# A change to a kernel

A Trainium2 kernel in raw Bass. Each change is traced through the code before it is run; then its result is given, and at the end why.

## The inputs

From the reference program:

~~~python
D_MODEL = 1024
BATCH = 1
SEQ = 512
DEPTH = 1
HEAD_DIM = 64
ROPE_THETA = 10000.0
RMS_EPS = 1e-6
NEG_INF = -1e30
Q_BLOCK = 64
A_HEADS = 8
IDX_HEADS = 8
IDX_DIM = 32
DSA_TOPK_MAX = 256
B_HEADS = 8
B_KV_HEADS = 2
B_GROUP = B_HEADS // B_KV_HEADS
CMP_LEN = 32
CMP_STRIDE = 16
CMP_HIDDEN = 128
SLC_LEN = 64
SLC_TOPN = 16
WINDOW = 512
N_GROUPS = 4
EXPERTS_PER_GROUP = 8
N_EXPERTS = N_GROUPS * EXPERTS_PER_GROUP
TOP_K_INNER = 2
D_EXPERT = 256
MOE_BLOCK = 256
IN_SPLITS = (A_HEADS * HEAD_DIM, HEAD_DIM, HEAD_DIM, IDX_HEADS * IDX_DIM, IDX_DIM, IDX_HEADS,
             B_HEADS * HEAD_DIM, 6 * B_KV_HEADS * HEAD_DIM, 3 * B_HEADS, D_MODEL, D_MODEL)
IN_WIDTH = sum(IN_SPLITS)
SPLIT_POINTS = tuple(int(v) for v in np.cumsum(IN_SPLITS)[:-1])
N_HEADS = 8
QK_NOPE_DIM = 128
QK_ROPE_DIM = 64
V_HEAD_DIM = 128
Q_LORA_RANK = 3 * D_MODEL // 8
KV_LORA_RANK = D_MODEL // 4
Q_BLOCK_2 = 128
CONV_CHANNELS = D_MODEL
CONV_WIDTH = 31
D_FF = 4 * D_MODEL
N_BRANCHES = 2
def setup_inputs(seed=0):
    out = dict(first_inputs(seed))
    for name, value in second_inputs(seed + 1).items():
        if name != "x":
            out[name + "_2"] = value
    for name, value in third_inputs(seed + 2).items():
        if name != "x":
            out[name + "_3"] = value
    return out
def setup_inputs(seed=0):
    import zlib
    import numpy as np
    out = dict(_drawn_inputs(seed))
    spreads = {}
    factors = {'b_group': 8.0, 'fox_bf_3': 4.84}
    for name, (base, spread) in spreads.items():
        noise = np.random.default_rng([zlib.crc32(name.encode()), seed]).standard_normal(out[name].shape)
        drawn = base * np.exp(spread * noise) if base else spread * noise
        out[name] = jnp.asarray(drawn.astype(out[name].dtype))
    for name, factor in factors.items():
        out[name] = (out[name] * factor).astype(out[name].dtype)
    return out
~~~

## The kernel

This version passes the check below. Parts that the changes do not touch are left out, as marked.

~~~python
from collections import deque
from contextlib import ExitStack
import numpy as np
import concourse.bass as bass
from concourse import mybir
ALU = mybir.AluOpType
ACT = mybir.ActivationFunctionType
F32 = mybir.dt.float32
F32R = mybir.dt.float32r
U32 = mybir.dt.uint32
I32 = mybir.dt.int32
AX = mybir.AxisListType.X
# ... lines 13 to 73 left out
class Signal:
    def __init__(self, sem):
        self.sem, self.n, self.at = sem, 0, {}
    def __call__(self, key):
        return self.sem, self.at.get(key, 0)
# ... lines 79 to 87 left out
class Lane:
    def __init__(self, engine, own, ends, name):
        self.go, self.own, self.ends, self.name = engine, own, ends, name
        self.passed, self.last, self.tile = {}, None, 0
    def wait_ge(self, sem, val):
        if val and self.passed.get(sem, 0) < val:
            self.passed[sem] = val
            self.go.wait_ge(sem, val)
    def inc(self, signal, key=None, by=1):
        signal.n += by
        if key is not None:
            assert signal.at.get(key, signal.n) == signal.n, key
            signal.at[key] = signal.n
        self.last = (signal.sem, signal.n)
        return signal.sem, by
    def end(self, stage):
        self.ends[stage, self.name] = self.last
    def ended(self, stage, name):
        return self.ends.get((stage, name)) or (self.own.sem, 0)
class Slab:
    def __init__(self, slot, pieces, before):
        self.slot, self.pieces, self.before, self.freed, self.also = slot, pieces, before, None, []
# ... lines 110 to 114 left out
def build(nc, a, out):
    with ExitStack() as ctx:
# ... lines 117 to 163 left out
        ev, hi, own_a = signal("s_ev"), signal("s_hi"), signal("s_act")
        dv, lo, own_v = signal("s_dv"), signal("s_lo"), signal("s_dve")
        pl = signal("s_pl")
# ... lines 167 to 182 left out
        def vcol(name, k):
            return vec[:, VCOL[name] + k:VCOL[name] + k + 1]
# ... lines 185 to 209 left out
        def stream(slot, w, cols, K=8, ring=(0, 1, 2)):
            s, v = columns(slot, w, cols, K)
            first = len(tiles)
            for c in range(0, sum(m for _, m in cols), P):
                tile(s, v[:, :, c:min(c + P, v.shape[2])], K, ring)
            slabs[s].freed = (lo, ("lo", len(tiles) - 1))
            return list(range(first, len(tiles)))
# ... lines 217 to 219 left out
        def act_hi(e, upto):
            while e.tile <= min(upto, e.tile_end):
# ... lines 222 to 227 left out
        def dve_lo(e, upto):
            while e.tile <= min(upto, e.tile_end):
# ... lines 230 to 255 left out
        def idle_products(e, bank, n):
            o = CCOL["cm"][0]
            for _ in range(n):
# ... lines 259 to 278 left out
            e.go.tensor_tensor(N.acc[:], N.acc[:], N.square(k)[:], ALU.add).then_inc(*e.inc(dv, (N.tag, "add", k)))
        def pe_sum(e, N):
            e.wait_ge(*dv((N.tag, "add", N.K - 1)))
            products_at(e, [(N.bank[:, i:i + 1], N.acc[:, P * i:P * i + P], ones[:, 0:1]) for i in range(NT)], (N.tag, "sum"))
        def act_root(e, N):
            e.wait_ge(*mm((N.tag, "sum")))
            e.wait_ge(*dv("eps"))
            e.go.activation(N.root, N.bank[:, 0:NT], ACT.Sqrt, bias=eps, scale=1.0 / N.n).then_inc(*e.inc(ev, (N.tag, "root")))
# ... lines 287 to 289 left out
        def pe_spread(e, N):
            e.wait_ge(*dv((N.tag, "recip")))
            items = []
            for i in range(NT):
                c = N.root[:, i:i + 1]
                items.append((N.bank[:, P * i:P * i + P], bass.AP(tensor=c.tensor, offset=c.offset, ap=[c.ap[0], [0, P]]), ident))
# ... lines 296 to 301 left out
        def dve_diagonal(e, N):
# ... lines 303 to 308 left out
            e.go.tensor_reduce(N.root, four(N.acc[:]), AX, ALU.add).then_inc(*e.inc(dv, (N.tag, "sum")))
        def act_root_of(e, N):
            e.wait_ge(*dv((N.tag, "sum")))
            e.go.activation(N.root, N.root, ACT.Sqrt, bias=eps, scale=1.0 / N.n).then_inc(*e.inc(ev, (N.tag, "root")))
# ... lines 313 to 375 left out
        otok = [room(512) for _ in range(4)]
        work = [room(512) for _ in range(2)]
# ... lines 378 to 392 left out
        first = [(sA[m // 2], wA[m // 2], P * (m % 2), P, None, "rope", qa[:, m, :]) for m in range(4)]
        first += [(sD, wD, 0, P, None, "copy", kcr), (sD, wD, 128, P, None, "copy", vcr)]
        first += [(sD, wD, 256, P, None, "rope", ksl)]
        first += [(sD, wD, 384, P, i, "copy", vsl[:, i, :]) for i in range(NT)]
        first += [(sB, wB, 0, P, None, "rope", ka)]
        first += [(sB, wB, 192 + P * m, P, None, "rope32", qi[:, m, :]) for m in range(2)]
        first += [(sB, wB, 128, 64, i, "copy", va[:, i, :]) for i in range(NT)]
        G_Q = len(first)
        first += [(sC, wC, P * m, P, None, "both", qbr[:, m, :]) for m in range(4)]
        first += [(sE, wE, 288, P, None, "rope32", ki), (sE, wE, 0, P, None, "rope", kwi)]
        first += [(sE, wE, 128, 160, i, "gates", vwi[:, i, :]) for i in range(NT)]
        NG = len(first)
        G_KC, G_VC, G_VSL = 4, 5, 10
        turned_ = [g for g in range(NG) if first[g][5] in ("rope", "rope32", "both")]
        nth = {g: r for r, g in enumerate(turned_)}
        split_t = {}
        for g in range(1, NG):
            if first[g][4] is None:
                tile(first[g][0], first[g][1][:, :, first[g][2]:first[g][2] + P], 8, (3, 4))
# ... lines 412 to 428 left out
        def raw_of(g):
            m = g - G_Q
            return qbn[:, m, :] if first[g][5] == "both" else tm[nth[g] % 4][:]
# ... lines 432 to 442 left out
        def p1_act(e):
# ... lines 444 to 453 left out
            for g in range(NG):
                kind, dst, b = first[g][5], first[g][6], ps[g % 4]
# ... lines 456 to 460 left out
                n = first[g][3] if first[g][4] is not None else 512
                if kind == "gates":
                    i = first[g][4]
# ... lines 464 to 466 left out
                elif kind in ("rope", "both"):
                    f = -0.125 if g < 4 or kind == "both" else 1.0
                    r = nth[g]
                    e.go.activation(dst, b[:], ACT.Copy, scale=f).then_inc(*e.inc(own_a))
                    e.wait_ge(*dv(("sw", r - 3) if r >= 3 else ("h1", 7)))
                    for q in range(4):
                        to, of = 32 * q, 32 * (q ^ 1)
                        e.go.activation(ps[5 + r % 3][to:to + 32, :], b[of:of + 32, :], ACT.Copy, scale=f if q % 2 else -f
# ... lines 475 to 496 left out
        def p1_dve(e):
# ... lines 498 to 507 left out
            for k in range(8):
                e.go.scalar_tensor_tensor(out=h[:, k, :], in0=x[:, k, :], scalar=vcol("norm_mix", k), in1=n1.bank[:],
# ... lines 510 to 521 left out
            def rope(g):
                r, dst = nth[g], first[g][6]
                narrow = first[g][5] == "rope32"
# ... lines 525 to 530 left out
                if first[g][5] == "both" and r >= 4:
# ... lines 532 to 549 left out
        def p1_pe(e):
# ... lines 551 to 560 left out
            for g in range(NG):
                s, w, c, n, i, _, _ = first[g]
# ... lines 563 to 575 left out
                if g and first[g - 1][5] == "rope32":
# ... lines 577 to 651 left out
        for i in range(NT):
            units1.append(("c", i, 0))
# ... lines 654 to 669 left out
        for t in range(LAST):
# ... lines 671 to 676 left out
            if scores_at(t):
                i, hh = scores_at(t)
                turn_keys.append(("sc", 8 * (i - 1) + hh))
                taken1["sc", 8 * (i - 1) + hh] = (ev, ("relu", 8 * (i - 1) + hh))
            if t in turn_at:
                turn_keys.append(("turn", *turn_at[t]))
# ... lines 683 to 694 left out
        for j in (0, 1):
            slabs[tiles[gate_t[2 * j]][0]].also.append(slabs[sC].freed)
        gates1 = ([h[:, m, :] for m in range(8)] + [kcr, vcr] + [tabs[:, j, :] for j in range(4)] + [qi[:, j, :] for j in range(2)])
        gate_at = {}
        for m in range(16):
            for part, t in enumerate(((0, 0, 1), (3, 4, 5))[m] if m < 2 else [6 * m - 5 + 2 * s for s in range(3)]):
                gate_at.setdefault(t, []).append((m, part))
        def gate_ends(t):
            return [m for m, part in gate_at.get(t, []) if part == 2]
# ... lines 704 to 726 left out
        def att1_pe(e):
# ... lines 728 to 746 left out
            for t in range(LAST):
# ... lines 748 to 751 left out
                for m, part in gate_at.get(t, []):
# ... lines 753 to 816 left out
        def att1_act(e):
            e.tile_end = gate_t[15]
            e.wait_ge(*dv(("roped", len(turned_) - 1)))
            for t in range(LAST):
                if t < NU:
# ... lines 822 to 826 left out
                    if kind == "c":
                        e.go.activation(sv_of(t), sv_of(t), ACT.Exp, scale=-1.0).then_inc(*e.inc(ev, ("exp", t)))
                    else:
                        e.go.activation(tm[t % 4][:, 0:n], scores1.bank(("u", t))[:, 0:n], ACT.Exp, bias=M[:, hh:hh + 1], scale=-1.0,
# ... lines 831 to 848 left out
        def att1_dve(e):
            e.tile_end = gate_t[15]
            side = side0 = sel = None
            for t in range(LAST):
                if t < NU:
# ... lines 854 to 868 left out
                    else:
# ... lines 870 to 872 left out
                        e.go.tensor_tensor_reduce(out=b[:, 0:n], in0=b[:, 0:n], in1=mask, scale=1.0, scalar=3e38, op0=ALU.add,
# ... lines 874 to 876 left out
                if t < NU and ni < NT:
# ... lines 878 to 888 left out
                    elif st == 8:
# ... lines 890 to 904 left out
                if 0 <= t - 1 < NU and units1[t - 1][0] == "c":
# ... lines 906 to 909 left out
                    e.go.tensor_reduce(S[:, 0:8], sv, AX, ALU.add).then_inc(*e.inc(dv, ("sum", 4 * i)))
# ... lines 911 to 917 left out
                if t in fin_at:
# ... lines 919 to 934 left out
                    elif br == 3:
# ... lines 936 to 940 left out
        class Merge:
            def __init__(self, tag, gate, gcol, yw, src, high, low, done, free, dst, add, rot, bias=None, lead=0):
# ... lines 943 to 946 left out
                for c in range(2):
                    held.append((columns(next(rot), gate, [(gcol + 512 * c, 512)]), columns(next(rot), yw, [(512 * c, 512)])))
                self.order = [("gate", m) for m in range(lead)]
                for m in range(8):
                    self.order += [("gate", m + lead)] if m + lead < 8 else []
                    self.order.append(("wy", m))
                for what, m in self.order:
# ... lines 954 to 956 left out
                    mine.append(len(tiles) - 1)
                    if m % 4 == 3:
                        slabs[sw_].freed = (lo, ("lo", mine[-1]))
        def merge_pe(e, M, src, then=None, banks=None, begun=0):
            for what, m in M.order:
                if what == "gate":
                    if m >= 3:
                        e.wait_ge(*ev((M.tag, "sig", m - 3)))
                    elif banks is not None:
# ... lines 966 to 971 left out
                elif banks is not None:
# ... lines 973 to 976 left out
        def merge_act(e, M, ready=None, then=None):
            for n, (what, m) in enumerate(M.order):
# ... lines 979 to 993 left out
                elif then is not None:
                    then(m)
        def merge_dve(e, M, then=None, between=None):
            for n, (what, m) in enumerate(M.order):
# ... lines 998 to 1012 left out
                if M.bias:
                    i = e.go.scalar_tensor_tensor(out=d, in0=b, scalar=vcol(M.bias, m), in1=g, op0=ALU.add, op1=ALU.mult)
# ... lines 1015 to 1034 left out
        def rotate(*slots_):
            while True:
# ... lines 1037 to 1039 left out
        for j, (c, w_) in enumerate(((0, "w_br_a"), (0, "w_br_b"), (1, "w_br_a"), (1, "w_br_b"))):
            yE_s.append(columns(4 + j, a[w_], [(512 * c, 512)], 4))
            if j >= 2:
                slabs[yE_s[-1][0]].also.append((dv, ("fin", 15)))
        for j in range(16):
# ... lines 1045 to 1047 left out
            yE_t.append(len(tiles) - 1)
# ... lines 1049 to 1087 left out
        def grown(e, k):
            e.go.activation(h[:, k, :], x[:, k, :], ACT.Copy, scale=vcol("norm_ffn", k)).then_inc(*e.inc(ev, ("h2", k)))
        def mixE_dve(e):
# ... lines 1091 to 1103 left out
            for m in range(8):
# ... lines 1105 to 1107 left out
                e.go.tensor_scalar(lw[:, m, :], lw[:, m, :], vcol("norm_ffn", m), None, ALU.mult).then_inc(*e.inc(dv, ("lw", m)))
# ... lines 1109 to 1153 left out
        c4 = [room(4) for _ in range(8)]
# ... lines 1155 to 1164 left out
        rowb = [room(1024) for _ in range(2)]
        xg = [room(1024) for _ in range(2)]
        xgT = [room(8, P) for _ in range(2)]
# ... lines 1168 to 1170 left out
        assert room.top <= 9216, room.top
# ... lines 1172 to 1195 left out
        def route_pe(e):
# ... lines 1197 to 1210 left out
            products_at(e, [(ps[7][:, i:i + 1], n2.acc[:, P * i:P * i + P], ones[:, 0:1]) for i in range(NT)], ("n2", "sum"))
# ... lines 1212 to 1216 left out
            def spread_columns(bank, v, key):
                items = []
                for i in range(NT):
                    c = v[:, i:i + 1]
                    items.append((bank[:, P * i:P * i + P], bass.AP(tensor=c.tensor, offset=c.offset, ap=[c.ap[0], [0, P]]), ident))
# ... lines 1222 to 1228 left out
        def route_act(e):
            e.wait_ge(*mm("logits"))
            e.go.activation(lgT[0:36, :], ps[6][0:36, :], ACT.Copy).then_inc(*e.inc(ev, "lgT"))
            e.wait_ge(*mm(("n2", "sum")))
            e.wait_ge(*dv("eps"))
            e.go.activation(r2, ps[7][:, 0:4], ACT.Sqrt, bias=eps, scale=1.0 / D).then_inc(*e.inc(ev, ("n2", "root")))
            grown(e, 7)
            e.wait_ge(*dv(("n2", "recip")))
            for i in range(NT):
                for c in range(2):
                    e.wait_ge(*tp(("row", i, c)))
                    e.go.activation(rowb[i][:, 512 * c:512 * c + 512], ps[row_nth[i, c] % 4][:], ACT.Copy, scale=r2[:, i:i + 1]
# ... lines 1241 to 1366 left out
        moe_w = [[None, None] for _ in range(2 * NB)]
# ... lines 1368 to 1380 left out
        def more_sp(e):
            for h_ in range(2 * NMAIN, 2 * NB):
# ... lines 1383 to 1385 left out
                for j, _ in moe_w[h_]:
# ... lines 1387 to 1537 left out
        def if_more(e, v, body, mine, last=None):
# ... lines 1539 to 1562 left out
        def back_act(e):
            def square(n, k0, k1):
                for k in range(k0, k1):
                    e.go.activation(squares[n][:, k, :], x[:, k, :], ACT.Square, scale=(1.0, vcol("norm_final", k))[n]
# ... lines 1567 to 1570 left out
            for k in range(8):
                e.wait_ge(*dv(("xm", NMAIN - 1, k)))
                e.go.activation(hpV[0][:, k, :], x[:, k, :], ACT.Copy, scale=gain34[:, k:k + 1]).then_inc(*e.inc(ev, ("hpV", k)))
# ... lines 1574 to 1581 left out
            e.wait_ge(*mm(("n4", "sum")))
            e.go.activation(roots[1], n4.bank[:, 0:NT], ACT.Copy, scale=1.0 / D).then_inc(*e.inc(ev, "mean4"))
# ... lines 1584 to 1586 left out
        def back_dve(e):
# ... lines 1588 to 1595 left out
            e.conv = e.inputs = 0
# ... lines 1597 to 1610 left out
            e.go.memset(ureg[:, :, 0:30], 0.0).then_inc(*e.inc(dv, "pad2"))
# ... lines 1612 to 1624 left out
        cv, oT = room(8, 512), room(8, 512)
        room.top += 4096
        hb2 = [[room(512) for _ in range(4)] for _ in range(2)]
        cq, ckv = room(3, 512), room(2, 512)
        room.top = ARENA - 2 * 542 - 248
        cw, ureg = room(8, 31), room(2, 542)
# ... lines 1631 to 1642 left out
        def head_weights(j):
            v = slots[8 + j][:, 0:2304].rearrange("p (k n) -> p k n", k=3)
            pieces = []
            for k in range(3):
                src = a["w_uq_2"][P * k:P * k + P, 768 * j:768 * j + 768].rearrange("p (h d) -> p h d", h=4)
                pieces.append((v[:, k, 0:512].rearrange("p (h d) -> p h d", h=4), src[:, :, 0:128]))
                pieces.append((v[:, k, 512:768].rearrange("p (h d) -> p h d", h=4), src[:, :, 128:192]))
            uq.append((slab(8 + j, pieces), v))
# ... lines 1651 to 1657 left out
        for t in fill_t[6:]:
            low_on_pool.add(t)
            slabs[tiles[t][0]].freed = (pl, ("lo", t))
        K1 = len(slabs)
        for s in range(K0, K1):
            if slabs[s].before is None:
                slabs[s].also.append(MOE_END)
# ... lines 1665 to 1671 left out
        def filled(j):
            return (dv if j % 2 else ev)(("fill", j))
        def p2_sp(e):
            e.wait_ge(*MOE_END[0](MOE_END[1]))
            e.go.dma_start(cw, a["conv2T"]).then_inc(*e.inc(in_cw, "cw", 16))
        def p2_pe(e):
# ... lines 1678 to 1719 left out
            for j in range(2, P2_FILL):
                e.wait_ge(*dv(("p2", j)))
                pe_tile(e, fill_t[j], ps[j][:], hpN, (lambda k: pl(("hpN", k))) if j == 2 else None)
# ... lines 1723 to 1750 left out
        def fill_act(e, j):
            if j % 2 == 0:
                e.wait_ge(*mm(("tile", fill_t[j])))
                e.wait_ge(*dv(("fill", j - 1)))
                if j == 0:
                    e.wait_ge(*dv(("scaled", 0)))
                e.go.activation(sig_of(j)[:], fill_bank(j)[:], ACT.Tanh, scale=0.5).then_inc(*e.inc(ev, ("fill", j)))
            act_hi(e, fill_t[j] + 2)
        def fill_dve(e, j):
            m = j // 2
            if j < 2:
                e.wait_ge(*mm(("tile", fill_t[j])))
# ... lines 1763 to 1786 stand in the diff
                        e.go.tensor_scalar(cw, cw, 0.5, None, ALU.mult).then_inc(*e.inc(dv, "cw"))
# ... lines 1788 to 1805 stand in the diff
                                          op1=ALU.mult).then_inc(*e.inc(dv, (tag, k)))
        def p2_pool(e):
            for k in range(8):
                e.wait_ge(*ev(("hpN", k)))
                e.go.tensor_tensor(hpN[1][:, k, :], hpn_u(k)[:], hpN[0][:, k, :].bitcast(F32), ALU.subtract).then_inc(*e.inc(pl, ("hpN", k)))
        def p2_dve(e):
            def take(g):
                e.wait_ge(*mm(("tile", qk_t[g])))
                e.go.tensor_tensor(qk_dst[g], ps[g][:], r34[:], ALU.mult).then_inc(*e.inc(dv, ("p2", g)))
            def norm(k0, k1):
                for k in range(k0, k1):
                    e.wait_ge(*pl(("hpN", k - 2)))
# ... lines 1818 to 1844 left out
            e.go.tensor_tensor(ps[4][:], ps[4][:], sin64, ALU.mult).then_inc(*e.inc(own_v))
            e.go.tensor_tensor(tm[7][:], tm[7][:], cos64, ALU.mult).then_inc(*e.inc(own_v))
            e.wait_ge(*e.last)
            for h_ in range(2):
                e.go.tensor_tensor(half(kr[h_], 64 * h_), half(tm[7], 64 * h_), half(ps[4], 64 * h_), ALU.add
                                   ).then_inc(*e.inc(dv, "kr" if h_ else None))
            e.wait_ge(*dv("pad2"))
            e.wait_ge(*ev("r3row"))
            for j in range(P2_FILL):
                fill_dve(e, j)
# ... lines 1855 to 1861 stand in the diff
        MIDWAY, ENDING = {1: "kn", 0: "vv"}, {3: "qr", 2: "qn"}
        fill_end = [FILL2 * (j + 1) // (16 - P2_FILL) for j in range(16 - P2_FILL)]
        def dealt(t):
            for j, end in enumerate(fill_end):
                if t < end:
                    first = fill_end[j - 1] if j else 0
                    return 24 * j + 24 * max(t + 1 - first, 0) // (end - first)
# ... lines 1869 to 1874 stand in the diff
                if r == 0:
                    e.wait_ge(*(pl if fill_t[j] in low_on_pool else lo)(("lo", fill_t[j])))
                    if j > P2_FILL:
                        e.wait_ge(*filled(j - 1))
                p, k, w_ = pair_of(fill_t[j]), r // 3, r % 3
                i = e.go.matmul(ps[5][:], p[w_ // 2][:, k, :], hpN[w_ % 2][:, k, :], start=r == 0, stop=r == 23)
                if r == 23:
                    i.then_inc(*e.inc(mm, ("tile", fill_t[j])))
                e.fill += 1
        def roped_pair(hh):
            return hb2[hh // 2 % 2][1]
        def head2_pe(e, hh, part):
# ... lines 1887 to 1894 left out
            elif part == "qn":
# ... lines 1896 to 1898 left out
            elif part == "kn":
# ... lines 1900 to 1909 left out
        def head2_act(e, hh, part):
# ... lines 1911 to 1915 left out
            if part == "qr":
                e.wait_ge(*mm(("s2", 4 * (hh - 3) + 3)))
                e.go.activation(roped_pair(hh), ps[3][:], ACT.Copy, scale=-SC2).then_inc(*e.inc(own_a))
                e.wait_ge(*(dv(("qr", hh - 2)) if hh else dv("kr")))
                for q in range(4):
                    to, of = 32 * q, 32 * (q ^ 1)
                    e.go.activation(tm[7][to:to + 32, :], ps[3][of:of + 32, :], ACT.Copy, scale=-SC2 if q % 2 else SC2
                                    ).then_inc(*e.inc(ev if q == 3 else own_a, ("qr", hh) if q == 3 else None))
            elif part == "qn":
                e.wait_ge(*mm(("s2", last)))
                e.go.activation(qn, ps[3][:], ACT.Copy, scale=-SC2).then_inc(*e.inc(ev, ("qn", hh)))
            elif part == "kn":
# ... lines 1928 to 1939 left out
        def att2_pe(e):
            e.fill = 0
# ... lines 1942 to 1952 left out
            for t in range(STEPS2):
# ... lines 1954 to 1971 left out
                if 0 <= t - 2 < NU2:
# ... lines 1973 to 1976 left out
                    e.wait_ge(*pl(("dg2", t - 2)))
# ... lines 1978 to 1980 left out
                if 0 <= t - 3 < NU2:
# ... lines 1982 to 1985 left out
                    e.wait_ge(*ev(("oT", hh - 1)))
# ... lines 1987 to 1991 left out
        def att2_act(e):
            for part in ("qr", "qn", "kn", "vv"):
                head2_act(e, 0, part)
            for t in range(STEPS2):
                ahead = units2[t][0] + 1 if t < NU2 and units2[t][0] < 7 else None
                if t < NU2:
                    hh, i = units2[t]
                    s, m, n = tm[t % 4], sm[t % 12], P * (i + 1)
                    e.wait_ge(*dv(("mx2", t, "two")))
                    e.wait_ge(*tp(("t2", t - 4)))
                    e.go.activation(s[:, 0:n], ps[t % 2][:, 0:n], ACT.Exp, bias=m[:, 0:1], scale=-1.0, accum_out=m[:, 2:3]
                                    ).then_inc(*e.inc(ev, ("e2", t)))
                if 0 <= t - 2 < NU2:
                    i, p = units2[t - 2][1], tm[4 + (t - 2) % 2]
                    e.wait_ge(*mm(("o2", t - 4)))
                    e.wait_ge(*dv(("x3", 7)))
                    turns2.take(e, ("t2", t - 2), p[:, 0:P * (i + 1)], turns2.bank(("t2", t - 2))[:, 0:P * (i + 1)])
                if 0 <= t - 3 < NU2 and units2[t - 3][1] == 0:
                    hh = units2[t - 3][0]
                    e.wait_ge(*mm(("o2", t - 3)))
                    e.go.activation(oT[:, hh, :], ps[4][:], ACT.Copy).then_inc(*e.inc(ev, ("oT", hh)))
                if ahead is not None and units2[t][1] in MIDWAY:
                    head2_act(e, ahead, MIDWAY[units2[t][1]])
                for j in fills_at(t):
# ... lines 2016 to 2021 stand in the diff
                if t == NU2 + 1:
                    act_hi(e, mN[0].tiles[1])
        def att2_pool(e):
            for t in range(STEPS2):
                if 0 <= t - 1 < NU2:
                    e.wait_ge(*dv(("rc2", t - 1)))
                    e.wait_ge(*tp(("t2", t - 3)))
                    e.go.tensor_scalar(dg[(t - 1) % 2], ident, sm[(t - 1) % 12][:, 3:4], None, ALU.mult).then_inc(*e.inc(pl, ("dg2", t - 1)))
                for j in fills_at(t):
                    if j + 2 < 16:
                        u = fill_t[j + 2]
# ... lines 2033 to 2038 stand in the diff
                e.go.scalar_tensor_tensor(out=x[:, k, :], in0=x[:, k, :], scalar=vcol("norm_final", k), in1=r3row[:],
                                          op0=ALU.mult, op1=ALU.mult).then_inc(*e.inc(dv, ("x3", k)))
            for t in range(STEPS2):
                if 0 <= t - 1 < NU2:
                    m = sm[(t - 1) % 12]
                    e.wait_ge(*ev(("e2", t - 1)))
                    e.go.reciprocal(m[:, 3:4], m[:, 2:3]).then_inc(*e.inc(dv, ("rc2", t - 1)))
                if t < NU2:
                    hh, i = units2[t]
                    b, m, n = ps[t % 2], sm[t % 12], P * (i + 1)
                    e.wait_ge(*mm(("s2", t)))
                    e.go.tensor_tensor_reduce(out=b[:, 0:n], in0=b[:, 0:n], in1=cm(i), scale=1.0, scalar=3e38, op0=ALU.add,
# ... lines 2051 to 2058 left out
                conv_dve(e, CONV2)
                for j in fills_at(t):
                    fill_dve(e, j)
        n_ln = Norm("nln", 8, D, tm[4], tm[5:7], roots[0], ps[7])
        def ln_pe(e, m):
            if m == 3:
                e.wait_ge(*dv(("qr", 7)))
                e.wait_ge(*pl(("cvadd", 7)))
                products(e, ps[6][:], [(ones, tm[7][:])], "cvsum")
            if m == 5:
                e.wait_ge(*ev(("vv", 7)))
                pe_sum(e, n_ln)
            if m == 6:
                pe_spread(e, n_ln)
# ... lines 2073 to 2079 stand in the diff
        def ln_act(e, m):
            if m == 4:
                for k in range(8):
                    e.wait_ge(*dv(("cv0", k)))
                    act_square(e, n_ln, k, cv[:, k, :])
            if m == 5:
                act_root(e, n_ln)
            if m == 7:
                for k in range(8):
                    e.wait_ge(*dv(("cvn", k)))
                    e.go.activation(cv[:, k, :], cv[:, k, :], ACT.Silu, bias=vcol("conv_ln_b_2", k)).then_inc(*e.inc(ev, ("cvs", k)))
        def last_taps(e, n):
            conv_dve(e, 8 if n < 8 else len(taps2))
        def ln_dve(e, m):
            if m == 4:
# ... lines 2095 to 2098 left out
                for k in range(8):
                    e.go.tensor_tensor(cv[:, k, :], cv[:, k, :], tm[3][:], ALU.subtract).then_inc(*e.inc(dv, ("cv0", k)))
# ... lines 2101 to 2105 left out
            if m == 6:
                dve_row(e, n_ln)
                scaled(e, n_ln, cv, cv, "conv_ln_g_2", "cvn")
        merged2 = at("merged2", 144 * KB, [P, 8, 512])
        mo = oT
# ... lines 2111 to 2114 left out
        mN = [Merge("mNa", w2, 2752, a["w_o_attn_2"], oT, hiN, at("oT_lo", 96 * KB, [P, 8, 512], F32R), lambda k: ev(("oT", k)),
                    [(mm, ("o2", NU2 - 1))], merged2, False, rot, lead=2)]
        mN.append(Merge("mNb", w2, 3776, a["w_pw2_2"], cv, hiN, at("cv_lo", 80 * KB, [P, 8, 512], F32R), lambda k: ev(("cvs", k)),
                        [(mm, ("tile", mN[0].wy[7]))], merged2, True, rot, "b_pw2_2", lead=1))
        oN = [t for c in range(2) for t in stream(next(rot), a["w_out_2"], [(512 * c, 512)])]
        slabs[N_FIRST].also.append((mm, ("qn", 7)))
        slabs[N_FIRST + 1].also += [(mm, ("s2", NU2 - 1)), (mm, ("qn", 7)), (pl, ("lo", fill_t[15]))]
# ... lines 2122 to 2124 left out
        def mixN_act(e):
# ... lines 2126 to 2136 left out
            for m in range(8):
                e.wait_ge(*pl(("x6", m)))
                e.go.activation(hpN[0][:, m, :], x[:, m, :], ACT.Copy, scale=vcol("norm_mlp_pre_2", m)).then_inc(*e.inc(ev, ("hpF", m)))
            act_root_of(e, n7)
        def add_norm(e, N, src, gain, tag, then):
            dve_recip(e, N)
            dve_row(e, N)
            for k in range(8):
                e.go.scalar_tensor_tensor(out=src[:, k, :], in0=src[:, k, :], scalar=vcol(gain, k), in1=N.bank[:], op0=ALU.mult,
# ... lines 2146 to 2150 left out
        def add_pool(e, src, tag):
            for k in range(8):
                e.wait_ge(*dv((tag, "part", k)))
                e.go.tensor_tensor(x[:, k, :], x[:, k, :], src[:, k, :], ALU.add).then_inc(*e.inc(pl, (tag, k)))
        def norm_split_dve(e, N, gain, hp, tag, bufs, then=None):
# ... lines 2156 to 2159 left out
            for k in range(8):
                e.wait_ge(*dv((tag, k - len(bufs))))
                e.go.scalar_tensor_tensor(out=bufs[k % len(bufs)][:], in0=x[:, k, :], scalar=vcol(gain, k), in1=N.bank[:], op0=ALU.mult,
# ... lines 2163 to 2174 left out
        def mixN_dve(e):
# ... lines 2176 to 2183 left out
            def low(k):
                e.wait_ge(*ev(("hpF", k)))
                e.go.scalar_tensor_tensor(out=hpN[1][:, k, :], in0=x[:, k, :], scalar=vcol("norm_mlp_pre_2", k),
# ... lines 2187 to 2190 left out
        def mixN_pe(e):
            banks = [ev(("e2", NU2 - 2)), ev(("e2", NU2 - 1)), turns2.taken(("t2", NU2 - 1)), ev(("vv", 7)), ev(("oT", 7)), filled(15)]
# ... lines 2193 to 2209 left out
        yF = cv
# ... lines 2211 to 2222 left out
        def ffn_pe(e):
            def first_k(k):
                e.wait_ge(*pl(("x6", k)))
# ... lines 2226 to 2251 left out
        def ffn_act(e):
# ... lines 2253 to 2281 left out
            for k in range(8):
                e.wait_ge(*pl(("x8", k)))
                e.go.activation(hpU[0][:, k, :], x[:, k, :], ACT.Copy, scale=vcol("norm_g_3", k)).then_inc(*e.inc(ev, ("hpU", k)))
            act_root_of(e, n9)
        def ffn_dve(e):
# ... lines 2287 to 2320 left out
            def lowU(k):
                e.wait_ge(*ev(("hpU", k)))
                e.go.scalar_tensor_tensor(out=hpU[1][:, k, :], in0=x[:, k, :], scalar=vcol("norm_g_3", k),
# ... lines 2324 to 2338 left out
        raws = [room(515) for _ in range(2)]
        ig, aM, Am = (room(512) for _ in range(3))
# ... lines 2341 to 2350 left out
        for hh in range(4):
            ml_t.append(stream(next(rot), w3, [(256 * hh, 256), (1024 + 256 * hh, 256)])
# ... lines 2353 to 2358 left out
        for hh in range(8):
            fox_t.append(stream(next(rot), w3, [(5128 + 1024 * q + P * hh, P) for q in range(4)]))
        SP_ = len(slabs)
        m3.append(Merge("m3b", w3, 12304, a["w_branch_3"][1], y3, hi3, lo3, lambda k: dv(("take", ("F", "ot", 4 * k + 3))),
                        [(mm, ("F", "o", 31)), (dv, ("take", ("F", "ot", 31)))], merged3, True, rot, lead=1))
        for g in range(4):
            pool_t.append(stream(next(rot), w3, [(9232 + 256 * g, 256), (10256 + 256 * g, 256)]))
        m3.append(Merge("m3c", w3, 13328, a["w_branch_3"][2], y3, hi3, lo3, lambda k: dv(("yP", k)),
# ... lines 2367 to 2374 left out
        def gates_pe(e):
# ... lines 2376 to 2387 left out
            for k in range(8):
                e.wait_ge(*pl(("x8", k)))
# ... lines 2390 to 2398 left out
        def gates_act(e):
            e_ = tm[1]
            def tap0(q):
                e.wait_ge(*dv(("M", "ev", q, 0)))
                e.go.activation(hb3[1][:, q, :], raws[q % 2][:, 0:512], ACT.Copy, scale=conv3[:, channel(0, q), 0:1]
# ... lines 2404 to 2415 left out
            e.go.activation(e_[0:12, :], e_[0:12, :], ACT.Exp, scale=-1.0).then_inc(*e.inc(own_a))
# ... lines 2417 to 2426 left out
            e.go.activation(ig[0:4, :], ig[0:4, :], ACT.Exp, scale=-1.0).then_inc(*e.inc(ev, "floor"))
# ... lines 2428 to 2432 left out
            for q in range(4):
                b = hb3[1][:, q, :]
                e.wait_ge(*dv(("M", "cv", 0, q)))
# ... lines 2436 to 2438 left out
        def conv3_dve(e, hh, q):
            r, o, ch = raws[q % 2], hb3[(hh + 1) % 2][:, q, :], channel(hh, q)
            e.wait_ge(*ev(("M", "tap0", q, hh)))
            for k in range(1, 4):
                if k > 1:
                    e.wait_ge(*e.last)
                e.go.scalar_tensor_tensor(out=o, in0=r[:, k:k + 512], scalar=conv3[:, ch, k:k + 1], in1=o, op0=ALU.mult,
                                          op1=ALU.add).then_inc(*e.inc(dv if k == 3 else own_v, ("M", "cv", hh, q) if k == 3 else None))
        def take0(e, q):
            e.wait_ge(*mm(("tile", ml_t[0][q])))
            dst = tm[7][:]
            if q < 4:
                e.wait_ge(*dv(("M", "cv", 0, q - 2)))
                dst = raws[q % 2][:, 3:515]
            e.go.tensor_tensor(dst, SM.bank(q, 0)[:], r9[:], ALU.mult).then_inc(*e.inc(dv, ("M", "ev", q, 0)))
        def gates_pool(e):
            for k in range(8):
                e.wait_ge(*ev(("hp3", k)))
                e.go.tensor_tensor(hp3[1][:, k, :], tm[4 + k % 3][:], hp3[0][:, k, :].bitcast(F32), ALU.subtract
                                   ).then_inc(*e.inc(pl, ("hp3", k)))
        def gates_dve(e):
# ... lines 2460 to 2463 left out
            def norm(k0, k1):
                for k in range(k0, k1):
                    e.wait_ge(*pl(("hp3", k - 3)))
                    g.scalar_tensor_tensor(out=tm[4 + k % 3][:], in0=x[:, k, :], scalar=vcol("norm_g_3", k), in1=r9[:], op0=ALU.mult,
# ... lines 2468 to 2525 left out
        class Stage3:
            def __init__(self, tag, plan, n, units, lag):
                self.tag, self.units, self.lag = tag, units, lag
                keys, self.nth, self.evicted = [], {}, []
                for t in range(-1, n):
                    if 0 <= t - 2 < units:
                        keys.append((tag, "t", t - 2))
                    if 0 <= t - lag < units:
                        keys.append((tag, "ot", t - lag))
                    for q, hh in plan[t]:
                        if q in ("v0", "v1", "v"):
                            keys.append((tag, q, hh))
                        else:
                            self.nth[q, hh] = len(self.evicted)
                            self.evicted.append((tag, "ev", q, hh))
# ... lines 2541 to 2571 left out
        def ml_pe(e):
# ... lines 2573 to 2576 left out
            for t in range(-1, NM):
# ... lines 2578 to 2604 left out
                for q, hh in plan_m[t]:
# ... lines 2606 to 2618 left out
                    else:
# ... lines 2620 to 2622 left out
                        if q == 0 and hh < 2:
                            arrived = row9 if hh == 0 else lambda k: pl(("hp3", k))
# ... lines 2625 to 2628 left out
        def ml_take(e, key, mine):
# ... lines 2630 to 2637 left out
            elif key[1] == "ot":
# ... lines 2639 to 2644 left out
        def ml_act(e):
            def exp(t):
                if 0 <= t < 16:
# ... lines 2648 to 2650 left out
                    e.go.activation(w[:, 0:n], w[:, 0:n], ACT.Exp, bias=cols3[:, i, hh:hh + 1], scale=-1.0).then_inc(*e.inc(ev, ("M", "e", t)))
            def silu(hh, m):
                b = hb3[(hh + 1) % 2][:, m, :]
                e.wait_ge(*dv(("M", "cv", hh, m)))
                e.go.activation(b, b, ACT.Silu).then_inc(*e.inc(ev, ("M", "silu", hh, m)))
            for t in range(-1, NM):
# ... lines 2657 to 2669 left out
                for q, hh in plan_m[t]:
# ... lines 2671 to 2683 left out
                    if q < 4:
                        r, o, ch = raws[q % 2], hb3[(hh + 1) % 2][:, q, :], channel(hh, q)
                        e.wait_ge(*dv(("M", "cv", hh, q - 2) if q >= 2 else ("M", "cv", hh - 1, q + 2)))
# ... lines 2687 to 2689 left out
                        e.go.activation(o, r[:, 0:512], ACT.Copy, scale=conv3[:, ch, 0:1]).then_inc(*e.inc(ev, ("M", "tap0", q, hh)))
# ... lines 2691 to 2698 left out
        def ml_dve(e):
# ... lines 2700 to 2707 left out
            for t in range(-1, NM):
# ... lines 2709 to 2742 left out
                for q, hh in plan_m[t]:
                    if q in ("v0", "v1"):
                        ml_take(e, ("M", q, hh), True)
                    elif q == "row":
                        if hh == 0:
                            gates_dve2(e)
                    elif hh:
# ... lines 2750 to 2772 left out
        def gz_dve(e):
# ... lines 2774 to 2776 left out
            for j, t in enumerate(gz_t):
# ... lines 2778 to 2780 left out
                if j % 4 < 2:
                    i = e.go.scalar_tensor_tensor(out=y3[:, k, :], in0=y3[:, k, :], scalar=vcol("ml_norm_g_3", k), in1=tm[j % 3][:],
# ... lines 2783 to 2792 left out
        fb = [room(4, 512) for _ in range(2)]
        fg = [room(512) for _ in range(3)]
# ... lines 2795 to 2850 left out
        def fox_take(e, key, mine):
# ... lines 2852 to 2859 left out
            elif key[1] == "ot":
# ... lines 2861 to 2869 left out
        def fox_act(e):
            for t in range(-1, NF):
                if 0 <= t < 32:
# ... lines 2873 to 2875 left out
                    e.go.activation(w[:, 0:n], w[:, 0:n], ACT.Exp, bias=m[:, 0:1], scale=-1.0, accum_out=m[:, 2:3]).then_inc(*e.inc(ev, ("F", "e", t)))
                if 0 <= t - 2 < 32:
                    fox_take(e, ("F", "t", t - 2), False)
                for q, hh in plan_f[t]:
# ... lines 2880 to 2891 left out
                    if q == 0:
                        i_ = e.go.activation(buf[:, 0, :], b[:], ACT.Copy, scale=-128 ** -0.5)
                    elif q == 1:
                        i_ = e.go.activation(buf[:, 1, :], b[:], ACT.Copy)
                    elif q == 2:
# ... lines 2897 to 2902 left out
        def fox_dve(e):
# ... lines 2904 to 2911 left out
            for t in range(-1, NF):
                if 0 <= t < 32:
# ... lines 2914 to 2917 left out
                    e.go.tensor_tensor_reduce(out=w[:, 0:n], in0=ps[t % 2][:, 0:n], in1=w[:, 0:n], scale=1.0, scalar=3e38, op0=ALU.add,
# ... lines 2919 to 2933 left out
                for q, hh in plan_f[t]:
                    if q == "v":
                        fox_take(e, ("F", "v", hh), True)
                    elif q != "row":
# ... lines 2938 to 2978 left out
        def pool_dve(e):
            def out_(g):
                for m in range(2):
# ... lines 2982 to 2984 left out
                    e.go.scalar_tensor_tensor(out=y3[:, k, :], in0=ps[3 + k % 3][:], scalar=vcol("pool_scale_3", k), in1=tm[k % 4][:],
# ... lines 2986 to 3054 left out
        def load_slabs(e, upto):
            while e.tile < upto:
# ... lines 3057 to 3170 left out
        with nc.Block() as block:
            @block.sync
            def _(e):
                sp_program(Lane(e, own_s, ends, "sp"))
            @block.tensor
            def _(e):
                pe_program(Lane(e, own_t, ends, "pe"))
            @block.scalar
            def _(e):
                act_program(Lane(e, own_a, ends, "act"))
            @block.vector
            def _(e):
                dve_program(Lane(e, own_v, ends, "dve"))
            @block.gpsimd
            def _(e):
# ... lines 3186 to 3189 left out
def kernel(**inputs):
# ... lines 3191 to 3194 left out
    x = {k: _np.asarray(v) for k, v in inputs.items()}
# ... lines 3196 to 3223 left out
~~~

## The check

Each version is built for the chip and then run in the instruction-level simulator with its race detector on. The run must end, and the outputs must be finite and agree with the reference within bounds. A version can fail by a data race, a semaphore race, a deadlock, NaN or inf, wrong values, a read of memory that it has not written, or a refusal by the build. The simulator fills memory that was never written with NaN and refuses most reads of bytes that still belong to an earlier tile.

## Change 1, to the kernel above

~~~diff
--- before.py
+++ after.py
@@ -1763,24 +1763,30 @@
                 e.go.tensor_tensor(fill_bank(j)[:], fill_bank(j)[:], r34[:], ALU.mult).then_inc(*e.inc(dv, ("scaled", j)))
             dve_lo(e, fill_t[j] + 2)
             if j % 2:
-                while e.conv < 32 * (m - 1):
+                while e.conv < tap_start[max(m - 1, 0)]:
                     conv_dve(e, 1)
                 e.wait_ge(*ev(("fill", j - 1)))
                 e.wait_ge(*mm(("tile", fill_t[j])))
                 e.wait_ge(*dv(("cv", m - 2, 30)))
+                e.wait_ge(*ev(("cx", m - 2, SHARED - 1)))
                 if j == 1:
                     e.wait_ge(*dv(("scaled", 1)))
                 e.go.scalar_tensor_tensor(out=ureg[:, m % 2, 30:542], in0=sig_of(j)[:], scalar=1.0, in1=fill_bank(j)[:], op0=ALU.add,
                                           op1=ALU.mult).then_inc(*e.inc(dv, ("fill", j)))
                 e.inputs = m + 1
-        taps2 = [(m, k) for m in range(8) for k in range(32)]
+        SHARED = 6
+        def shared(m):
+            return SHARED if m < 7 else 0
+        taps2 = [(m, k) for m in range(8) for k in range(shared(m), 32)]
+        tap_start = [taps2.index((m, shared(m))) for m in range(8)]
         def conv_dve(e, n):
             for _ in range(n):
                 if e.conv >= len(taps2) or taps2[e.conv][0] >= e.inputs:
                     return
                 m, k = taps2[e.conv]
+                first, summed = shared(m), cv[:, 7, :]
                 b, u = ps[6 + k % 2][:], ureg[:, m % 2, min(k, 30):min(k, 30) + 512]
-                if k == 0:
+                if k == first:
                     e.wait_ge(*dv(("fill", 2 * m + 1)))
                     if m == 0:
                         e.wait_ge(*in_cw("cw"))
@@ -1788,18 +1794,39 @@
                         e.wait_ge(*dv(("ckv", 1)))
                     e.wait_ge(*dv("cw"))
                     e.wait_ge(*dv(("cv", m - 1, 31)))
-                    i = e.go.tensor_scalar(b, u, cw[:, m, 0:1], vcol("conv_b_2", m), ALU.mult, ALU.add)
-                elif k == 1:
-                    i = e.go.tensor_scalar(b, u, cw[:, m, 1:2], None, ALU.mult)
+                    i = e.go.tensor_scalar(b, u, cw[:, m, k:k + 1], vcol("conv_b_2", m), ALU.mult, ALU.add)
+                elif k == first + 1:
+                    i = e.go.tensor_scalar(b, u, cw[:, m, k:k + 1], None, ALU.mult)
                 elif k < 31:
                     e.wait_ge(*dv(("cv", m, k - 2)))
-                    i = e.go.scalar_tensor_tensor(out=cv[:, m, :] if k == 30 else b, in0=u, scalar=cw[:, m, k:k + 1], in1=b,
+                    if k == 30:
+                        e.wait_ge(*pl(("cvs", m - 1)))
+                    i = e.go.scalar_tensor_tensor(out=summed if k == 30 else b, in0=u, scalar=cw[:, m, k:k + 1], in1=b,
                                                   op0=ALU.mult, op1=ALU.add)
                 else:
                     e.wait_ge(*dv(("cv", m, 30)))
-                    i = e.go.tensor_tensor(cv[:, m, :], cv[:, m, :], b, ALU.add)
+                    i = e.go.tensor_tensor(summed, summed, b, ALU.add)
                 i.then_inc(*e.inc(dv, ("cv", m, k)))
                 e.conv += 1
+        def tap_room(k):
+            return oT[:, 6 + k % 2, :]
+        def shared_act(e, m, k):
+            e.wait_ge(*dv(("fill", 2 * m + 1)))
+            e.wait_ge(*dv("cw"))
+            if k:
+                last = (m, k - 2) if k > 2 else (m - 1, SHARED - k)
+                e.wait_ge(*pl(("cx", *last)))
+            e.go.activation(tap_room(k) if k else cv[:, m, :], ureg[:, m % 2, k:k + 512], ACT.Copy, scale=cw[:, m, k:k + 1]
+                            ).then_inc(*e.inc(ev, ("cx", m, k)))
+        def shared_pool(e, m, k):
+            if k:
+                e.wait_ge(*ev(("cx", m, k)))
+                e.wait_ge(*pl(("cx", m, k - 1)))
+                e.go.tensor_tensor(cv[:, m, :], cv[:, m, :], tap_room(k), ALU.add).then_inc(*e.inc(pl, ("cx", m, k)))
+        def shared_sum_pool(e, m):
+            e.wait_ge(*dv(("cv", m, 31)))
+            e.wait_ge(*pl(("cx", m, SHARED - 1)))
+            e.go.tensor_tensor(cv[:, m, :], cv[:, m, :], cv[:, 7, :], ALU.add).then_inc(*e.inc(pl, ("cvs", m)))
         def scaled(e, N, dst, src, gain, tag):
             for k in range(N.K):
                 e.go.scalar_tensor_tensor(out=dst[:, k, :], in0=src[:, k, :], scalar=vcol(gain, k), in1=N.bank[:], op0=ALU.mult,
@@ -1855,7 +1882,7 @@
         units2 = [(hh, i) for hh in range(8) for i in (3, 2, 1, 0)]
         NU2 = len(units2)
         STEPS2 = NU2 + 3
-        FILL2 = 34
+        FILL2 = 32
         CONV2 = 7
         turns2 = Turns([("t2", t) for t in range(NU2)], lambda k: False, (2,))
         SC2 = 192 ** -0.5
@@ -1869,6 +1896,17 @@
             return 24 * len(fill_end)
         def fills_at(t):
             return [P2_FILL + j for j, end in enumerate(fill_end) if end == t + 1]
+        shared_at, done_at = {}, {}
+        conv, inputs, left = 0, 2, [(m, k) for m in range(7) for k in range(SHARED)]
+        for t in range(STEPS2):
+            shared_at[t] = [left.pop(0) for _ in range(2) if left and left[0][0] < inputs]
+            for _ in range(CONV2):
+                if conv < len(taps2) and taps2[conv][0] < inputs:
+                    if taps2[conv][1] == 31 and taps2[conv][0] < 7:
+                        done_at.setdefault(t, []).append(taps2[conv][0])
+                    conv += 1
+            inputs += sum(j % 2 for j in fills_at(t))
+        assert not left and sum(len(v) for v in done_at.values()) == 7
         def fill_pe(e, upto):
             while e.fill < upto:
                 j, r = P2_FILL + e.fill // 24, e.fill % 24
@@ -2016,6 +2054,8 @@
                     fill_act(e, j)
                 if ahead is not None and units2[t][1] in ENDING:
                     head2_act(e, ahead, ENDING[units2[t][1]])
+                for m, k in shared_at[t]:
+                    shared_act(e, m, k)
                 if t == NU2:
                     e.tile_end = N_END + 1
                     act_hi(e, mN[0].tiles[0])
@@ -2033,6 +2073,10 @@
                         e.wait_ge(*hi(("hi", u)))
                         p = pair_of(u)
                         e.go.tensor_tensor(p[1], tiles[u][1], p[0].bitcast(F32), ALU.subtract).then_inc(*e.inc(pl, ("lo", u)))
+                for m, k in shared_at.get(t - 1, []):
+                    shared_pool(e, m, k)
+                for m in done_at.get(t - 1, []):
+                    shared_sum_pool(e, m)
         def att2_dve(e):
             head2_dve(e, 0)
             for k in range(8):
@@ -2073,7 +2117,7 @@
         def conv_sum_pool(e):
             e.wait_ge(*dv(("qr", 6)))
             for k in range(1, 8):
-                e.wait_ge(*dv(("cv", k, 31)))
+                e.wait_ge(*(dv(("cv", 7, 31)) if k == 7 else pl(("cvs", k))))
                 e.wait_ge(*pl(("cvadd", k - 1)))
                 e.go.tensor_tensor(tm[7][:], cv[:, 0, :] if k == 1 else tm[7][:], cv[:, k, :], ALU.add
                                    ).then_inc(*e.inc(pl, ("cvadd", k)))
~~~

### Trace

1. Hunks in order.
 - `fill_dve`: loop bound becomes `tap_start[max(m - 1, 0)]`; adds a wait on `ev(("cx", m - 2, SHARED - 1))` before `ureg[:, m % 2]` is refilled.
 - `taps2`: channels 0 to 6 keep taps 6 to 31 on DVE, channel 7 keeps all 32.
 - `conv_dve`: first and second taps move to k=6 and 7; the result goes to `summed = cv[:, 7, :]`, with a wait on `pl(("cvs", m - 1))`.
 - New `shared_act`, `shared_pool`, `shared_sum_pool`: taps 0 to 5 on ScalarE, tap 0 straight into `cv[:, m]` and taps 1 to 5 through `oT[:, 6]` and `oT[:, 7]`, summed on GpSimd into `cv[:, m]`.
 - `FILL2` goes from 34 to 32; tables `shared_at` and `done_at` are added.
 - `att2_act`, `att2_pool`: calls per step. `conv_sum_pool`: waits on `cvs` for k below 7.

2. Schedule by hand. `inputs = 2` in the table implies `P2_FILL` = 4 (its definition is left out). Then `fill_end` is 2, 5, 8, 10, 13, 16, 18, 21, 24, 26, 29, 32. Odd fills, which add a channel, fall at t = 4, 9, 15, 20, 25, 31 for m = 2 to 7.
 - `shared_at`: m=0 at t=0..2, m=1 at 3..5, m=2 at 6..8, m=3 at 10..12, m=4 at 16..18, m=5 at 21..23, m=6 at 26..28.
 - At t=28 the pair is (6,4), (6,5). Nothing is left over, so that half of the assert holds.

3. DVE taps at 7 per step. Channels 0 to 6 hold 26 taps each, so `tap_start` is 0, 26, 52, up to 182. The running count is 28 after t=3, 56 after t=7, 84 after t=11, 104 after t=14, 130 after t=19, 156 after t=24 and 182 after t=29. So `done_at` holds m = 0..6 at t = 3, 7, 11, 14, 19, 24, 29. Seven entries satisfy the assert. The order in `att2_dve` is `conv_dve(e, CONV2)` before the fills, as the table assumes. The catch-up loop never runs in these steps: at t=4 the count is 35 against 26, and at t=31 it is 182 against 156. After t=34 the count is 203 of 214, and `last_taps` takes the rest.

4. Does `ureg` get refilled too early? Fill m=2 at t=4 rewrites `ureg[:, 0]`. DVE readers end at `("cv", 0, 30)`, and ScalarE readers at `("cx", 0, 5)`, issued at t=2. Both are waited on. The last refill, m=7 at t=31, waits for (5,30) and `cx` (5,5). For m = 0 and 1 the key is absent and the wait is zero, which is right since there was no earlier tenant of that kind.

5. Is `cv[:, 7, :]` safe as the shared sum? Tap (m,30) writes it, tap (m,31) adds after waiting on (m,30), and `shared_sum_pool` reads it after `dv(("cv", m, 31))`. The next write waits on `pl(("cvs", m - 1))`. For channel 7, `shared(7)` is 0 and `summed` is its own row; its tap 30 waits on `cvs` 6. Arithmetic holds too: taps 0..5 plus taps 6..30, with the bias added once at k=6.

6. Banks: k=6 writes `ps[6]`, k=7 writes `ps[7]`, and (m,6) waits on (m-1,31), which read `ps[7]`. Even taps end in `summed` at k=30 and odd taps are added at 31. The chain is complete. GpSimd operands are `cv` and `oT`, from `room`, so its lack of PSUM access is not touched.

7. Rotation of the two rooms among taps. `tap_room(k)` is `oT[:, 6 + k % 2, :]`. For k=1 the wait is (m-1,5), room 7; for k=2 it is (m-1,4), room 6; for k=3 it is (m,1), room 7; for k=5 it is (m,3). Each names the true last reader of that room. GpSimd adds wait on `pl(("cx", m, k - 1))`, which meets the warning in the Trainium skill's "GPSIMD Engine Reference" about consecutive Pool instructions. Each room is guarded against the next tap, which leaves the other writer of those rows, taken in step 9.

8. Deadlock? ScalarE at t=1, tap (0,3), needs GpSimd's (0,1) at its step 1, behind `dg2` 0, which needs `rc2` 0 and so `e2` 0. The low-part work there needs `hi` of `fill_t[6]`, issued by `fill_act` earlier in the same ScalarE step. Tap (1,30) at t=7 needs `cvs` 0 from GpSimd step 4. Nothing in these printed waits points backwards.

9. Are the rows `oT[:, 6]` and `oT[:, 7]` free until attention writes them? `att2_act` writes `oT[:, hh, :]` when `units2[t - 3][1] == 0`: unit 27 (hh=6) at t=30, unit 31 (hh=7) at t=34. The printed guard there is only `e.wait_ge(*mm(("o2", t - 3)))`.
 - Last reader of row 6: GpSimd's (6,4), emitted from `shared_at.get(t - 1, [])` at GpSimd step 29, after that step's `dg2` 28.
 - What ScalarE has learned by its write at t=30: `o2` 27, and through `turns2.take` the transpose `t2` 28. PE waits on `dg2` 28 for it. That increment precedes the (6,4) add in GpSimd's queue, so it says nothing about the add's completion.
 - ScalarE's own last tap wait, (6,5) at t=28, is on `pl` (6,3), one short of (6,4).

10. Other paths to (6,4)? The first later GpSimd increment consumed by the attention pipeline is `dg2` 29 at GpSimd step 30, used by PE at t=31 for `t2` 29, after `o2` 27. DVE's taps at t=29 are (6,27) to (6,31); tap 30 waits on `cvs` 5, from GpSimd step 25. `mx2` 30 needs `s2` 30, with no printed GpSimd event that late. Fill 15 waits on `pl(("lo", fill_t[15]))`, issued at GpSimd step 25. `ahead` is None from t=28, so no `head2_act` part adds a wait. Some PE and DVE lines of these steps are left out, but the GpSimd program in print offers no increment after (6,4) that is needed before `o2` 27.

11. Row 7: last reader (6,5) at GpSimd step 29, writer at t=34 after `o2` 31. That follows `t2` 31, which waits on `dg2` 31 from step 32, a later `pl` count. Row 7 is ordered; row 6 is not. Earlier tenants of the `oT` and `cv` bytes at t=0 are set in left-out lines and stay open.

12. Weighing. Values, banks and the step tables hold. The unordered pair is ScalarE's write of `oT[:, 6, :]` at t=30 against GpSimd's read of it as tap room for (6,4). The Trainium skill's "Trainium Architecture — The Big Picture" says that engines run in parallel and synchronize only through semaphores. On a typical timing the read may well end first, leaving finite, right numbers, but no printed wait orders it, and the race detector is what should see it. The forecast is a data race, with a smaller chance that a left-out wait closes it.

Verdict before the run: it fails with a data race (chance of passing: 17 in 100).

### Result

The version failed with a data race.

~~~text
RaceCondition: Single-core race (core 0)
WRITE(arena_76) without proper synchronization with prior op READ(arena_76) which is Pool instruction #108, but this WRITE is only synchronized with Pool instructions through #107.
Prior Instruction I-22025 :  PL TensorTensor wait:S[s_pl]>=85 out=[dt.float32@arena_76_set+3072:[[20480, 128], [1, 512]]] in=[dt.float32@arena_76_set+3072:[[20480, 128], [1, 512]], dt.float32@arena_76_set+7168:[[20480, 128], [1, 512]]] op=AluOpType.add  update:S[s_pl]++1
Current Instruction I-14900 : ACT Activation wait:S[s_mm]>=767 out=[dt.float32@arena_76_set+7168:[[20480, 128], [1, 512]]] in=[dt.float32@ps4_set:[[512, 128], [1, 512]], 0, 1, 0] func=ActivationFunctionType.Copy  update:S[s_ev]++1
~~~

## Trying a fix

Steps 9 and 10 found this. Pool #108 is the (6, 4) add: output `cv[:, 6, :]` at +3072, input `oT[:, 6, :]` at +7168, the row ScalarE overwrites at t=30. Its knowledge stops at #107, likely `dg2` 28. The write needs `cx` (6, 4).

~~~diff
--- before.py
+++ after.py
@@ -2048,4 +2048,6 @@
                     hh = units2[t - 3][0]
                     e.wait_ge(*mm(("o2", t - 3)))
+                    if hh >= 6:
+                        e.wait_ge(*pl(("cx", 6, hh - 2)))
                     e.go.activation(oT[:, hh, :], ps[4][:], ACT.Copy).then_inc(*e.inc(ev, ("oT", hh)))
                 if ahead is not None and units2[t][1] in MIDWAY:
~~~

Head 6 now waits for (6, 4) and head 7 for (6, 5), the last readers of those rows. Both adds belong to GpSimd step 29 and need ScalarE work only up to t=28, so the waits at t=30 and t=34 should not deadlock. No space or increment is added. A later fault hidden by this one, around the convolution sum or in left-out lines, remains the main risk; passing is likely. Chance of passing: 83 in 100.

The patched version passed the check.

The check found neither this race nor a second fault or a deadlock in the patched version, which was not run on a chip. The patch cures the race. Its wait for head 7 adds no order that the printed `dg2` 31 path lacks. The wait for head 6 covers (6, 4), the last GpSimd reader of that row.

## Why change 1 failed

The deciding rule, from the Trainium skill's "Trainium Architecture — The Big Picture", is that engines synchronize only through semaphores. A chip has the same unordered pair: if the write lands first, channel 6 sums attention output (not run). In the original kernel these rows were not tap rooms, so the write had no GpSimd tap reader to wait for.

The trace in hindsight. Step 9 decided it, with step 10 excluding later Pool increments. In the printed code `dg2` 28 stands directly before the (6, 4) add in GpSimd's queue, so #107 in the message is that instruction, which the text on the fix called likely. The message confirms the pair and shows that no left-out line ordered it, the doubt step 10 left open. Step 2 inferred `P2_FILL` = 4 from `inputs = 2`. The earlier tenants of `oT` and `cv`, left open in step 11, raised no error in the patched version.

To carry over. When rows of a buffer that is written later are borrowed as scratch for another engine, check that the later writer is ordered after the last scratch reader, by a wait, its own or one it follows through other engines, on that reader's increment or on that of a later compute instruction or drain of the same engine, as `dg2` 31 does for row 7. A wait on an earlier increment of that engine, here `dg2` 28, does not cover it.
